# A change to a kernel

A Trainium2 kernel in raw Bass. Each change is traced through the code before it is run; then its result is given, and at the end why.

## The inputs

From the reference program:

~~~python
D_MODEL = 1024
BATCH = 1
SEQ = 256
DEPTH = 2
CHUNK = 64
Q_BLOCK = 128
N_GROUPS = 4
GROUP_WIDTH = D_MODEL // N_GROUPS
D_MIX = N_GROUPS * GROUP_WIDTH
HEAD_DIM = 64
N_HEADS_G = GROUP_WIDTH // HEAD_DIM
DIFF_D = HEAD_DIM // 2
Q_LORA = 256
KV_LORA = 128
QK_NOPE = 64
QK_ROPE = 32
V_HEAD = HEAD_DIM
ROPE_THETA = 10000.0
IDX_HEADS = 8
IDX_DIM = 32
TOPK_MAX = 256
BAND_CHUNKS = 8
REL_CLIP = 128
D_FF = 2816
N_EXPERTS = 8
TOP_K = 2
D_FF_EXPERT = 3584
N_DENSE = (DEPTH + 1) // 2
N_MOE = DEPTH // 2
EPS = 1e-6
IN_LAYOUT = (
    ('a_q', N_HEADS_G * 2 * DIFF_D), ('a_k', N_HEADS_G * 2 * DIFF_D), ('a_v', N_HEADS_G * 2 * DIFF_D),
    ('b_qd', Q_LORA), ('b_kvd', KV_LORA), ('b_kr', QK_ROPE),
    ('c_q', GROUP_WIDTH), ('c_k', GROUP_WIDTH), ('c_v', GROUP_WIDTH),
    ('c_qi', IDX_HEADS * IDX_DIM), ('c_ki', IDX_DIM), ('c_wi', IDX_HEADS),
    ('d_q', GROUP_WIDTH), ('d_k', GROUP_WIDTH), ('d_v', GROUP_WIDTH),
)
DEPTH_2 = 1
N_HEADS_NA = 8
GRID_W = 64
def setup_inputs(seed=0):
    out = dict(first_inputs(seed))
    for name, value in second_inputs(seed + 1).items():
        if name != "x":
            out[name + "_2"] = value
    return out
def setup_inputs(seed=0):
    import zlib
    import numpy as np
    out = dict(_drawn_inputs(seed))
    spreads = {}
    factors = {'mla_q_norm_g': 8.0, 'band_rel_bias': 2.978, 'ffn2_post_g_2': 3.524}
    for name, (base, spread) in spreads.items():
        noise = np.random.default_rng([zlib.crc32(name.encode()), seed]).standard_normal(out[name].shape)
        drawn = base * np.exp(spread * noise) if base else spread * noise
        out[name] = jnp.asarray(drawn.astype(out[name].dtype))
    for name, factor in factors.items():
        out[name] = (out[name] * factor).astype(out[name].dtype)
    return out
~~~

## The kernel

This version passes the check below. Parts that the changes do not touch are left out, as marked.

~~~python
import math
from contextlib import ExitStack
import concourse.bass as bass
import numpy as np
from concourse import mybir
F32 = mybir.dt.float32
F32R = mybir.dt.float32r
BF16 = mybir.dt.bfloat16
I32 = mybir.dt.int32
ALU = mybir.AluOpType
ACT = mybir.ActivationFunctionType
AX_X = mybir.AxisListType.X
P = 128
T = 256
NB = T // P
D = 1024
# ... lines 17 to 22 left out
LAYERS = 2
# ... lines 24 to 46 left out
MOE_CHUNK = OUT1_CHUNK + 4
# ... lines 48 to 59 left out
ADA_CHUNKS = LAYERS * 6 * 4
ADA_EARLY = 8
ADA_MID = 26
ADA_IN_B = 5
COL = {}
_at = 0
for _name, _n in (("mix_g", 16), ("ffn_g", 16), ("f1_g", 8), ("mp_g", 8), ("f2_g", 8), ("out_g", 8), ("ada_b", 96),
                  ("q_g", 4), ("kv_g", 2), ("c", 8)):
    COL[_name] = _at
    _at += _n
N_COLS = _at
# ... lines 71 to 78 left out
        self.kind, self.half, self.layer, self.gi = kind, half, layer, gi
# ... lines 80 to 82 left out
        self.kind, self.b, self.part, self.g, self.layer, self.su = kind, b, part, g, g.layer, su
# ... lines 84 to 86 left out
def attention_plan():
    groups, units = [], []
    count = {"su": 0, "bi": 0, "pu": 0, "fill": 0, "idx": 0, "comb": 0}
    def take(name):
        count[name] += 1
        return count[name] - 1
    for layer in range(LAYERS + 1):
        kinds = "ABCD" if layer < LAYERS else ["N0", "N1", "L0", "L1"]
        first = len(groups)
        for kind in kinds:
            groups.append(Group(kind[0], int(kind[1]) if len(kind) > 1 else 0, layer, len(groups)))
        for g in groups[first:]:
            g.fill0 = count["fill"]
            g.n_fills = {"A": 2, "B": 10, "C": 4, "D": 2, "N": 2, "L": 2}[g.kind]
            count["fill"] += g.n_fills
        for g in groups[first:]:
# ... lines 103 to 117 left out
GROUPS, UNITS = attention_plan()
# ... lines 119 to 129 left out
def piece_no(chunk, half=0):
# ... lines 131 to 154 left out
def program(nc, d):
    with ExitStack() as ctx:
# ... lines 157 to 173 left out
        gate_mix = sb("gate_mix", [P, D])
        gate_ffn = sb("gate_ffn", [P, D])
        Z = sb("Z", [P, Z_WORDS])
# ... lines 177 to 181 left out
        ident, ones = unit[:, 0:P], unit[:, P:2 * P]
        cols = sb("cols", [P, N_COLS])
        cossin = sb("cossin", [P, NB, 2, 16])
        gdiff = sb("gdiff", [P, LAYERS, HD])
        modc = sb("modc", [P, 32])
# ... lines 187 to 198 left out
        ps = ctx.enter_context(nc.psum_tensor("ps", [P, 8, 512], F32))
# ... lines 200 to 213 left out
        ada_acc = Z[:, 0:6 * D].rearrange("p (m n) -> p m n", m=6)
# ... lines 215 to 259 left out
        ada_half, ada_used = sem("ada_half"), sem("ada_used")
# ... lines 261 to 265 left out
        mod_ps, mod_ready, mod_cols = sem("mod_ps"), sem("mod_ready"), sem("mod_cols")
        sq_ready, xn_ready, xt_ps, xt_ready = (sem(n) for n in ("sq_ready", "xn_ready", "xt_ps", "xt_ready"))
        gemm_out = sem("gemm_out")
# ... lines 269 to 277 left out
        dve_chain, root_in, root_out, half_ready = (sem(n) for n in ("dve_chain", "root_in", "root_out", "half_ready"))
        moe_sems = []
        for sweep, tag in enumerate(("", "_overflow")):
# ... lines 281 to 283 left out
            if sweep == 0:
                m.update(full=full, hi_ready=hi_ready, lo_ready=lo_ready, piece_done=piece_done,
                         first=piece_no(MOE_CHUNK), freed=piece_no(MOE_CHUNK))
            else:
                m.update(full=full_o, lo_ready=lo_ready_o, hi_ready=sem("hi_ready_overflow"),
                         piece_done=sem("piece_done_overflow"), first=0, freed=SPLITS)
# ... lines 290 to 300 left out
        def _(sp):
            sp.dma_start(X[:, :, :], d["x"].rearrange("a (b p) n -> p (a b) n", p=P)).then_inc(x_in, 16)
            def load_chunks(first, count):
# ... lines 304 to 307 left out
                stream_turns(sp, count, 1, first, load)
# ... lines 309 to 333 left out
        def _(pool):
            def load_ada(a, turn=0):
                before = a - ADA_RING if a >= ADA_EARLY + ADA_RING else a - ADA_EARLY
                pool.wait_ge(ada_used, turn * ADA_RING + (before + 1))
                src = ada[bass.ds(turn * ADA_RING + a, 1)].rearrange("a p n -> (a p) n")
                pool.dma_start(ada_ring[:, a % ADA_RING, :], src).then_inc(ada_full[a % ADA_RING], 16)
            def load_adas(first, count):
                with pool.Fori(0, count // ADA_RING) as turn:
                    for a in range(first, first + ADA_RING):
# ... lines 343 to 358 left out
            load_adas(ADA_EARLY, ADA_RING)
            root(0, 2)
            us = units_of(0)
            for n, u in enumerate(us):
                if n == 0:
                    root(0, 4)
                    for a in range(ADA_EARLY, ADA_EARLY + ADA_IN_B):
                        load_ada(a + ADA_RING)
                a = ADA_EARLY + ADA_IN_B + n
# ... lines 368 to 370 left out
                    root(4, 8)
            root(0, 2)
            load_adas(ADA_RING + ADA_MID, ADA_CHUNKS - ADA_RING - ADA_MID)
            root(0, 2)
            attention_roots()
            pool.wait_ge(mod_ready, 12)
            pool.dma_start(Z[:, TRI_AT:TRI_AT + 2 * P], d["tri_iota"]).then_inc(late_in, 16)
            pool.dma_start(Z[:, RW_AT:RW_AT + 64], d["router"]).then_inc(late_in, 16)
            pool.dma_start(Z[:, LNM_AT:LNM_AT + 512], d["lnm"]).then_inc(late_in, 16)
            pool.dma_start(Z[:, NA_AT:NA_AT + 4096], d["na"]).then_inc(late_in, 16)
            pool.dma_start(Z[:, DIL_AT:DIL_AT + 4096], d["dil"]).then_inc(late_in, 16)
            root(0, 2)
            pool.dma_start(final_g, d["rows"][4:5, :].broadcast_to([P, D])).then_inc(rows_in, 16)
            pool.dma_start(f1_post_g, d["rows"][5:6, :].broadcast_to([P, D])).then_inc(rows_in, 16)
            pool.wait_ge(x_ready, 8)
            pool.dma_start(gate_mix[:, :], d["rows"][6:7, :].broadcast_to([P, D])).then_inc(rows_in2, 16)
            pool.dma_start(gate_ffn[:, :], d["rows"][7:8, :].broadcast_to([P, D])).then_inc(rows_in2, 16)
            for lo, hi in ((4, 6), (0, 2), (4, 6), (0, 2), (0, 4), (4, 6), (0, 2), (4, 6)):
                root(lo, hi)
        @block.tensor
        def _(pe):
            def mark(s):
                nc.tensor.matmul(ps[0:1, 7, 0:2], zero[:, 0:1], finite[:, 0:2], start=True, stop=True,
                                 skip_group_check=True).then_inc(s, 1)
            def transpose_x(t):
                for j in range(4):
                    for kt in (2 * j, 2 * j + 1):
                        for b in range(NB):
                            m = nc.tensor.transpose(ps[:, j, (kt % 2) * T + b * P:(kt % 2) * T + (b + 1) * P],
                                                    XN[:, b, kt * P:(kt + 1) * P], ident[:, :])
                    m.then_inc(xt_ps, 1)
            def product(out, xh, xl, at, n, last):
                slot, c = at
                wh, wl = WH[:, slot, c:c + 512], WL[:, slot, c:c + 512]
                nc.tensor.matmul(out, xh, wh, start=n, stop=False, skip_group_check=True)
                nc.tensor.matmul(out, xh, wl, start=False, stop=False, skip_group_check=True)
                return nc.tensor.matmul(out, xl, wh, start=False, stop=last, skip_group_check=True)
            def up_piece(chunk, half, turn, banks, pair):
                pe.wait_ge(lo_ready, turn * (2 * RING) + (piece_no(chunk, half) + 1))
                for b in range(NB):
                    for i in range(2):
                        kt = 2 * pair + i
                        xs = slice(b * P, (b + 1) * P)
# ... lines 414 to 421 stand in the diff
                    for pair in range(4):
                        up_piece(GEMM_CHUNK[g] + 2 * q + pair // 2, pair % 2, 0, banks, pair)
            def clear_y(banks):
                for j in banks:
                    nc.tensor.matmul(ps[:, j, :], zero[:, :], finite, start=True, stop=False,
                                     skip_group_check=True)
            def ffn(i):
                n0 = FFN_CHUNK[i]
                h0 = FF_STEPS * i
                clear_y(range(4))
                def turn_both():
                    for b in range(NB):
                        for f in range(2):
                            m = nc.tensor.transpose(ps[:, 6 + b, f * P:(f + 1) * P], hbuf[:, b, f * P:(f + 1) * P], ident[:, :])
                    m.then_inc(hT_ps, 1)
                def down_piece(chunk, f, turn, last):
                    pe.wait_ge(lo_ready, turn * (2 * RING) + (piece_no(chunk, f) + 1))
                    for b in range(NB):
                        for half in range(2):
                            m = product(ps[:, 2 * b + half, :], hTH[:, b, f, :], hTL[:, b, f, :],
                                        (piece_no(chunk, f) % SPLITS, half * 512), False, last and f == 1)
                    m.then_inc(piece_done, 1)
                for pair in range(4):
                    up_piece(n0 + pair // 2, pair % 2, 0, (4, 5), pair)
                def step(n, turn, s):
                    k = turn * 2 + (h0 + 1 + s)
                    for pair in range(4):
                        if pair == 0:
                            pe.wait_ge(h_ready, k)
                        up_piece(n + pair // 2, pair % 2, turn, (4, 5), pair)
                        if pair == 0:
                            turn_both()
                    pe.wait_ge(hT_ready, k)
                    for f in range(2):
                        down_piece(n + 2, f, turn, False)
                stream_turns(pe, FF_STEPS - 1, 3, n0 + 2, step)
                pe.wait_ge(h_ready, h0 + FF_STEPS)
                turn_both()
# ... lines 460 to 479 stand in the diff
                f = g.fill0
                def wanted(i):
                    return first <= i < end
                def begin(f):
                    if f >= 1:
                        pe.wait_ge(filled, f)
                def tiles(srcs):
                    for i, src in enumerate(srcs):
                        for b in range(NB):
                            a = src(b)
                            m = nc.tensor.transpose(ps[0:a.shape[-1], 7, i * T + b * P:i * T + (b + 1) * P], a, ident[:, :])
                    return m
                def pair(col):
                    return [lambda b, c=c: PROJ[:, b, c:c + P] for c in (col, col + P)]
                if g.kind in "AD" or g.kind in "NL":
                    base = {"A": (A_Q, A_K), "D": (D_Q, D_K)}.get(g.kind)
                    if base is None:
                        h0 = (8 if g.kind == "L" else 0) + 4 * g.half
                        base = (h0 * HD, D + h0 * HD)
                    for c in base:
                        begin(f)
                        tiles(pair(c)).then_inc(fill_ps, 1)
                        f += 1
                if g.kind == "C":
                    for c in (C_Q, C_K, C_QI):
                        begin(f)
                        tiles(pair(c)).then_inc(fill_ps, 1)
                        f += 1
                    begin(f)
                    pe.wait_ge(c_ready, g.layer + 1)
                    tiles([lambda b: PROJ[:, b, C_KIREP:C_KIREP + P]]).then_inc(fill_ps, 1)
                if g.kind == "B":
                    if wanted(0):
                        begin(f)
                        pe.wait_ge(latent_in, 32 * (g.layer + 1))
                        pe.wait_ge(b_normed, g.layer + 1)
                        tiles(pair(B_QD)).then_inc(fill_ps, 1)
                    if wanted(1):
                        begin(f + 1)
                        tiles([lambda b: PROJ[:, b, B_KVD:B_KVD + P]]).then_inc(fill_ps, 1)
                    for b in range(NB):
                        if wanted(2 + b):
# ... lines 522 to 603 left out
            def route():
# ... lines 605 to 613 left out
                nc.tensor.matmul(ps[:, 7, 8:16], ones[:, :], r_sel[:, 0, :], start=False, stop=True)
                nc.tensor.matmul(ps[:, 7, 16:24], ones[:, :], r_sel[:, 0, :], start=True, stop=False)
                nc.tensor.matmul(ps[:, 7, 16:24], ones[:, :], r_sel[:, 1, :], start=False, stop=True).then_inc(rank_ps, 1)
            def experts(m):
                def piece(local, half, turn, e_pieces):
                    pe.wait_ge(m["lo_ready"], turn * (2 * RING) + e_pieces + (m["first"] + 2 * local + half + 1))
# ... lines 620 to 639 left out
                def gather(number):
                    pe.wait_ge(m["psel"], number)
# ... lines 642 to 646 left out
                def scatter(number):
                    pe.wait_ge(m["ye_ready"], number)
# ... lines 649 to 652 left out
                        mm.then_inc(m["sc_ps"], 1)
                clear_y(range(2))
                if m["sweep"] == 1:
                    for _ in range(SPLITS):
                        mark(m["piece_done"])
                gather(1)
                with pe.Fori(0, EXPERTS) as e:
                    turn_e = e * (EX_CHUNKS // RING)
                    e_pieces = e * (2 * EX_CHUNKS)
                    k_e = e * EX_STEPS
                    pe.wait_ge(m["xg_ready"], e + 1)
                    ups(0, 0, 0, e_pieces, range(4))
                    scatter(e + 1)
                    ups(2, 1, 0, e_pieces, range(1))
                    pe.wait_ge(m["h_ready"], k_e + 1)
                    turn_h(0)
                    ups(2, 1, 0, e_pieces, range(1, 4))
                    pe.wait_ge(m["sc_added"], e * 2 + 2)
                    clear_y(range(2))
                    pe.wait_ge(m["hT_ready"], k_e + 1)
                    downs(4, 0, 0, e_pieces, False)
                    with pe.Fori(0, (EX_STEPS - 2) // 2) as t:
                        for par in range(2):
                            local = 5 + 3 * par
                            k = t * 2 + k_e + (2 + par)
                            ups(local, par, t, e_pieces, range(1))
                            pe.wait_ge(m["h_ready"], k)
                            turn_h(1 - par)
                            ups(local, par, t, e_pieces, range(1, 4))
                            pe.wait_ge(m["hT_ready"], k)
                            downs(local + 2, 1 - par, t, e_pieces, False)
                    pe.wait_ge(m["h_ready"], k_e + EX_STEPS)
                    turn_h(1)
                    pe.wait_ge(m["wsel"], e + 1)
                    for b in range(NB):
                        mm = nc.tensor.transpose(ps[:, 6, b * P:(b + 1) * P], WSEL[:, b, :], ident[:, :])
                    mm.then_inc(m["ct_ps"], 1)
                    gather(e + 2)
                    pe.wait_ge(m["hT_ready"], k_e + EX_STEPS)
                    downs(EX_CHUNKS - 1, 1, 0, e_pieces, True)
                scatter(EXPERTS + 1)
                pe.wait_ge(m["sc_added"], 2 * EXPERTS + 2)
# ... lines 695 to 702 stand in the diff
                gemm(2 * layer)
                pe.wait_ge(gemm_out, 2 * sum(GEMM_GROUPS[:2 * layer + 1]))
# ... lines 705 to 718 stand in the diff
                    ffn(0)
                else:
                    route()
                    experts(moe_sems[0])
                    pe.wait_ge(route_ready, 1)
                    over = pe.value_load(flag[0:1, 0:1], min_val=0, max_val=1)
                    with pe.If(over > 0):
                        experts(moe_sems[1])
            pe.wait_ge(xn_ready, 10)
            transpose_x(6)
            pe.wait_ge(xt_ready, 28)
            ffn(1)
            pe.wait_ge(xn_ready, 12)
            transpose_x(7)
            pe.wait_ge(xt_ready, 32)
            gemm(4)
            attention(2)
            pe.wait_ge(xn_ready, 14)
            transpose_x(8)
            pe.wait_ge(xt_ready, 36)
            gemm(5)
            pe.wait_ge(xn_ready, 16)
            transpose_x(9)
            pe.wait_ge(xt_ready, 40)
            ffn(2)
        @block.scalar
        def _(act):
            def loads(pairs, s):
                for dst, src in pairs:
                    act.dma_start(dst, src).then_inc(s, 16)
            loads([(cols[:, :], d["cols"])], cols_in)
            loads([(unit[:, :], d["unit"])], cols_in)
            act.wait_ge(cols_in, 32)
            act.activation(csilu[:, :], cols[:, COL["c"]:COL["c"] + KT], ACT.Silu).then_inc(csilu_ready, 1)
            act.wait_ge(ada_ahead[3], 16)
            loads([(lam_in, d["lam"].broadcast_to([P, 256]).rearrange("p (l n) -> p l n", l=LAYERS)),
                   (gate_mix[:, :], d["rows"][0:1, :].broadcast_to([P, D])),
                   (gate_ffn[:, :], d["rows"][1:2, :].broadcast_to([P, D])),
                   (gdiff[:, :, :].rearrange("p l n -> p (l n)"), d["gdiff"].broadcast_to([P, LAYERS * HD])),
                   (cossin[:, :, :, :].rearrange("p b c n -> p (b c n)"), d["cossin"]),
                   (alibi[:, :], d["alibi"]), (cmask[:, :], d["cmask"]), (band[:, :], d["band"][0])], const_in)
            def squares(t):
# ... lines 761 to 764 left out
                if t == 8:
                    for b in range(NB):
                        for half in range(2):
                            cs = slice(half * 512, (half + 1) * 512)
                            act.activation(YB[:, b, cs], XN[:, b, cs], ACT.Square,
# ... lines 770 to 784 left out
            def ahead_hi(first):
                for half in range(SPLITS):
                    split_hi(first + half // 2, half % 2)
# ... lines 788 to 834 left out
            def result_squares(src, number, s, count):
                for b in range(NB):
                    act.wait_ge(s, count - 1 + b)
                    act.activation(XN[:, b, :], src[:, b, :], ACT.Square,
                                   accum_out=ss[:, 4 + b:5 + b]).then_inc(res_sq, 1)
            def copy_fills(g, first, end):
                qk = QK[:, g.gi % 2, :]
                f = g.fill0
                def fill(f, dst, src, scale=1.0, last=True):
                    if not first <= f - g.fill0 < end:
# ... lines 845 to 857 left out
                if g.kind == "B":
                    for i, (c, w) in enumerate(((B_QD, 256), (B_KVD, 128)) if first == 0 else ()):
# ... lines 860 to 864 left out
                    for kt in range(2):
                        at = COL["q_g"] + 2 * g.layer + kt
                        fill(f, qk[:, kt * T:(kt + 1) * T], ps[:, 7, kt * T:(kt + 1) * T], cols[:, at:at + 1], kt == 1)
                    at = COL["kv_g"] + g.layer
                    fill(f + 1, qk[:, 512:768], ps[:, 7, 0:T], cols[:, at:at + 1])
# ... lines 870 to 875 left out
            def probabilities(u):
                par = u.su % 2
                if u.su >= 2:
                    name, number = release(UNITS[u.su - 2])
                    act.wait_ge({"idx": idx_added, "comb": combined, "pT": pT_ps}[name], number)
# ... lines 881 to 886 left out
                for h in range(4):
                    s = head_slot(h)
                    ins = act.activation(PR[:, par, s, 0:u.nk], src[:, s, 0:u.nk], ACT.Exp, bias=nmax[:, par, s:s + 1],
# ... lines 890 to 907 left out
            def route():
                act.wait_ge(route_max, 1)
                for b in range(NB):
                    act.activation(r_exp[:, b, :], r_logit[:, b, 0:8], ACT.Exp, bias=r_nv1[:, b:b + 1])
                    ins = act.activation(r_e2[:, b:b + 1], r_top[:, b, 1:2], ACT.Exp, bias=r_nv1[:, b:b + 1])
                ins.then_inc(route_exp, 1)
            def experts(m):
# ... lines 915 to 927 left out
                def gathered(number):
                    act.wait_ge(m["xg_ps"], number)
                    for j in range(KT):
                        ins = act.activation(XG[:, j, :], ps[:, 2 + j // 4, (j % 4) * P:(j % 4 + 1) * P], ACT.Identity,
                                             scale=xscale[:, j:j + 1], bias=modc[:, 16 + j:17 + j])
                    ins.then_inc(m["xg_full"], 1)
                    act.wait_ge(m["xg_full"], number)
# ... lines 935 to 974 left out
            for layer in range(LAYERS):
# ... lines 976 to 978 left out
                if layer == 1:
                    loads([(gate_ffn[:, :], d["rows"][3:4, :].broadcast_to([P, D]))], gates_in)
                else:
                    act.wait_ge(ada_used, ADA_EARLY)
# ... lines 983 to 1000 left out
                if layer == 0:
                    loads([(gate_mix[:, :], d["rows"][2:3, :].broadcast_to([P, D]))], gates_in)
# ... lines 1003 to 1012 left out
            ahead_hi(FFN_CHUNK[1])
            squares(6)
            xt_split_hi(6)
            ffn(1)
            result_squares(YB, 1, y_out, 4)
            ahead_hi(GEMM_CHUNK[4])
            squares(7)
            xt_split_hi(7)
            gemm_copy(4)
            attention(2)
            squares(8)
            ahead_hi(GEMM_CHUNK[5])
            xt_split_hi(8)
            gemm_copy(5)
            result_squares(YB, 2, gemm_out, 2 * sum(GEMM_GROUPS))
            ahead_hi(FFN_CHUNK[2])
            squares(9)
            xt_split_hi(9)
            ffn(2)
            result_squares(YB, 3, y_out, 6)
        @block.vector
        def _(dve):
            linked = [0]
            def link(ins):
                linked[0] += 1
                ins.then_inc(dve_chain, 1)
                dve.wait_ge(dve_chain, linked[0])
            def ada_step(a, turn=0, m6=None):
                q = a % 4
                acc = ada_acc[:, (a % 24) // 4, :] if m6 is None else ada_acc[:, bass.ds(m6, 1), :].rearrange("p a n -> p (a n)")
                if m6 is None and ADA_RING <= a < ADA_EARLY:
                    dve.wait_ge(ada_ahead[a - ADA_RING], 16)
                    w = ada_places[a - ADA_RING]
                else:
                    loads = (a if a < ADA_RING else a - len(ADA_AHEAD)) // ADA_RING + 1
                    dve.wait_ge(ada_full[a % ADA_RING], turn * (16 * 4 // ADA_RING) + 16 * loads)
                    w = ada_ring[:, a % ADA_RING, :]
                if q == 0:
                    nc.vector.tensor_scalar(acc, w[:, 0:D], csilu[:, 0:1], None, ALU.mult).then_inc(ada_half, 1)
                else:
                    dve.wait_ge(ada_used, turn * 4 + a)
                    nc.vector.scalar_tensor_tensor(acc, w[:, 0:D], csilu[:, 2 * q:2 * q + 1], acc, ALU.mult,
                                                   ALU.add).then_inc(ada_half, 1)
# ... lines 1056 to 1081 stand in the diff
                    ins = nc.vector.tensor_scalar(out, sums, 1.0 / width, EPS, ALU.mult, ALU.add)
                roots[0] += 1
                ins.then_inc(root_in, 1)
                dve.wait_ge(root_out, roots[0])
            def normalise(t):
                dve.wait_ge(sq_ready, SQUARES[t])
                if t == 8:
                    inverse_root((rstd[:, 0:4], ss[:, 0:4], 512))
                    for b in range(NB):
                        for half in range(2):
                            cs = slice(half * 512, (half + 1) * 512)
                            ins = nc.vector.tensor_scalar(XN[:, b, cs], XN[:, b, cs],
                                                          rstd[:, 2 * b + half:2 * b + half + 1], None, ALU.mult)
                        ins.then_inc(xn_ready, 1)
                else:
                    inverse_root((rstd[:, 0:2], ss[:, 0:2], D))
                    for b in range(NB):
                        nc.vector.tensor_scalar(XN[:, b, :], X[:, b, :], rstd[:, b:b + 1], None,
                                                ALU.mult).then_inc(xn_ready, 1)
            def copy_xt(t):
                gain = {6: "f1_g", 7: "mp_g", 8: "out_g", 9: "f2_g"}.get(t)
                for j in range(4):
                    dve.wait_ge(xt_ps, 4 * t + j + 1)
                    if t in (1, 4):
                        nc.vector.tensor_copy(XT[:, 2 * j:2 * j + 2, :].rearrange("p k n -> p (k n)"), ps[:, j, :]).then_inc(xt_full, 1)
                        continue
                    for kt in (2 * j, 2 * j + 1):
                        src = ps[:, j, (kt % 2) * T:(kt % 2 + 1) * T]
                        if gain:
                            at = COL[gain] + kt
                            ins = nc.vector.tensor_scalar(XT[:, kt, :], src, cols[:, at:at + 1], None, ALU.mult)
                        else:
                            sh = (0 if t % 3 == 0 else 16) + kt
                            ins = nc.vector.tensor_scalar(XT[:, kt, :], src, xscale[:, kt:kt + 1], modc[:, sh:sh + 1],
                                                          ALU.mult, ALU.add)
                    ins.then_inc(xt_ready if t == 5 else xt_full, 1)
                if t == 5:
                    return
                for j in range(4):
                    dve.wait_ge(xt_hi, 4 * SPLIT_NO[t] + j + 1)
                    ks = slice(2 * j, 2 * j + 2)
                    nc.vector.tensor_tensor(XTL[:, ks, :], XT[:, ks, :], XTH[:, ks, :].bitcast(F32),
                                            ALU.subtract).then_inc(xt_ready, 1)
# ... lines 1125 to 1135 left out
            def add_gated(gate, s, count):
                for b in range(NB):
                    dve.wait_ge(s, count - 1 + b)
                    link(nc.vector.tensor_tensor(YB[:, b, :], YB[:, b, :], gate[:, :], ALU.mult))
                    nc.vector.tensor_tensor(X[:, b, :], X[:, b, :], YB[:, b, :], ALU.add).then_inc(x_ready, 1)
            def add_normed(row, number, factor):
                dve.wait_ge(res_sq, 2 * number)
                inverse_root((rstd[:, 4:6], ss[:, 4:6], D))
                for b in range(NB):
                    link(nc.vector.scalar_tensor_tensor(YB[:, b, :], YB[:, b, :], rstd[:, 4 + b:5 + b], row,
                                                        ALU.mult, ALU.mult))
                    nc.vector.scalar_tensor_tensor(X[:, b, :], YB[:, b, :], factor, X[:, b, :], ALU.mult,
                                                   ALU.add).then_inc(x_ready, 1)
# ... lines 1149 to 1180 left out
            def bias_table(u):
                at = 0 if u.b == 0 else 512
                if u.kind in "AC":
                    return alibi[:, at:at + 4 * u.nk].rearrange("p (s k) -> p s k", s=4)
                if u.kind == "D":
                    return band[:, at:at + 4 * u.nk].rearrange("p (s k) -> p s k", s=4)
                if u.kind == "B":
                    at = 0 if u.b == 0 else 128
                    return cmask[:, at:at + u.nk].unsqueeze(1).broadcast_to([P, 4, u.nk])
                return (na_bias if u.kind == "N" else dil_bias)[:, u.b, u.g.half]
            def bias(u):
# ... lines 1192 to 1197 left out
                link(nc.vector.scalar_tensor_tensor(src, src, scale, bias_table(u), ALU.mult, ALU.add))
                if u.kind == "C":
                    link(nc.vector.tensor_tensor(src, src, SEL[u.b].unsqueeze(1).broadcast_to([P, 4, u.nk]), ALU.add))
                nc.vector.tensor_reduce(nmax[:, par, :], src, AX_X, ALU.max, negate=True).then_inc(biased, 1)
            def index_add(u):
# ... lines 1203 to 1205 left out
                for h in range(4):
                    src = PR[:, par, head_slot(h), 0:nk]
                    at = 0 if b == 0 else 128
                    prev = cmask[:, at:at + nk] if u.part == 0 and h == 0 else work[0]
                    ins = nc.vector.scalar_tensor_tensor(work[0], src, w16[:, b, 4 * u.part + h:4 * u.part + h + 1], prev,
                                                         ALU.mult, ALU.add)
                    if h < 3:
                        link(ins)
# ... lines 1214 to 1218 left out
                for r in range(N_SEL // 8):
                    link(nc.vector.max(top8[:, :], work[r % 2]))
                    link(nc.vector.match_replace(work[1 - r % 2], top8[:, :], work[r % 2], TAKEN))
                link(nc.vector.tensor_scalar(SEL[b], work[0], TAKEN / 1.5, MASK, ALU.is_gt, ALU.mult))
            def finish(u):
# ... lines 1224 to 1231 left out
                link(nc.vector.reciprocal(rden[:, par, :], den[:, par, :]))
                if u.comb is None:
                    return
                link(nc.vector.tensor_scalar(rden[:, par, :], rden[:, par, :], lamc[:, 4 + u.layer:5 + u.layer], None, ALU.mult))
# ... lines 1236 to 1239 left out
                link(ins)
                for h in range(4):
                    s = head_slot(h)
                    p0, p1 = PR[:, 1 - par, s, 0:u.nk], PR[:, par, s, 0:u.nk]
                    ins = nc.vector.scalar_tensor_tensor(p0, p1, rden[:, par, h:h + 1], p0, ALU.mult, ALU.add)
                ins.then_inc(combined, 1)
            def store(u):
# ... lines 1247 to 1255 left out
                link(nc.vector.tensor_copy(dst, src))
                link(nc.vector.tensor_tensor(sq, dst, dst, ALU.mult))
                link(nc.vector.tensor_reduce(rstd[:, 4:8], sq, AX_X, ALU.add))
                inverse_root((rstd[:, 4:8], rstd[:, 4:8], HD))
                link(nc.vector.tensor_tensor(dst, dst, rstd[:, 4:8].unsqueeze(2).broadcast_to([P, 4, HD]), ALU.mult))
                nc.vector.tensor_tensor(dst, dst, gdiff[:, u.layer, :].unsqueeze(1).broadcast_to([P, 4, HD]),
                                        ALU.mult).then_inc(mixed, 1)
            def rope(x, b):
# ... lines 1264 to 1270 left out
                link(nc.vector.tensor_tensor(TR[:, 3, 0:n], x2, cos, ALU.mult))
                nc.vector.tensor_tensor(x1, TR[:, 0, 0:n], TR[:, 1, 0:n], ALU.subtract)
                link(nc.vector.tensor_tensor(x2, TR[:, 2, 0:n], TR[:, 3, 0:n], ALU.add))
# ... lines 1274 to 1284 left out
            def prepare(g):
                if g.kind == "B":
# ... lines 1287 to 1293 left out
                    if g.layer == 0:
                        for a in range(ADA_EARLY, ADA_EARLY + ADA_IN_B):
# ... lines 1296 to 1304 left out
            def attention(layer):
                us = units_of(layer)
                dve.wait_ge(gemm_out, 2 * sum(GEMM_GROUPS[:2 * layer + 1]))
                bias(us[0])
                for n, u in enumerate(us):
# ... lines 1310 to 1313 left out
                    if n + 1 < len(us) and us[n + 1].kind != "I":
                        bias(us[n + 1])
                    finish(u)
                    if layer == 0 and ADA_EARLY + ADA_IN_B + n < ADA_MID:
                        ada_step(ADA_EARLY + ADA_IN_B + n)
# ... lines 1319 to 1321 left out
            def route():
# ... lines 1323 to 1325 left out
                link(nc.vector.memset(r_take, -3.0e38))
                dve.wait_ge(route_ps, 1)
                link(nc.vector.tensor_copy(r_logit[:, :, 0:8], ps[:, 7, 0:16].rearrange("p (b n) -> p b n", b=NB)))
                for b in range(NB):
                    ins = nc.vector.max(r_top[:, b, :], r_logit[:, b, 0:8])
                link(ins)
                nc.vector.tensor_scalar(r_nv1, r_top[:, :, 0:1].rearrange("p b a -> p (b a)"), -1.0, None, ALU.mult).then_inc(route_max, 1)
                link(nc.vector.tensor_copy(r_take[:, :, 0:2], r_top[:, :, 0:2]))
                for b in range(NB):
                    ins = nc.vector.match_replace(r_marked[:, b, :], r_take[:, b, :], r_logit[:, b, :], 3.0e38)
                link(ins)
                nc.vector.tensor_scalar(r_sel, r_marked[:, :, 0:8], 1.0e38, None, ALU.is_ge).then_inc(route_sel, 1)
                dve.wait_ge(route_exp, 1)
                link(nc.vector.tensor_scalar(r_den, r_e2, 1.0, None, ALU.add))
                link(nc.vector.reciprocal(r_den, r_den))
                dve.wait_ge(route_sel, 1)
                link(nc.vector.tensor_tensor(r_comb, r_exp, r_sel, ALU.mult))
                link(nc.vector.tensor_tensor(r_comb, r_comb, r_den.unsqueeze(2).broadcast_to([P, NB, 8]), ALU.mult))
                dve.wait_ge(rank_ps, 1)
                link(nc.vector.scalar_tensor_tensor(r_rank[:, :, 0:8], ps[:, 7, 0:16].rearrange("p (b n) -> p b n", b=NB), 1000.0,
                                                    r_sel, ALU.add, ALU.mult))
                link(nc.vector.tensor_scalar(r_rank[:, :, 0:8], r_rank[:, :, 0:8], -1000.0, None, ALU.add))
                link(nc.vector.tensor_reduce(r_cnt[0:1, :], ps[0:1, 7, 16:24], AX_X, ALU.max))
                link(nc.vector.memset(YB, 0.0))
                nc.vector.tensor_scalar(flag[:, :], r_cnt[0:1, :], float(P), None, ALU.is_gt).then_inc(route_ready, 1)
            def experts(m):
                def lo(local, half, turn, e_pieces):
                    raw, slot = expert_piece(local, half)
                    dve.wait_ge(m["hi_ready"], turn * (2 * RING) + e_pieces + (m["first"] + 2 * local + half + 1))
# ... lines 1355 to 1365 left out
                def gathered_lo(number):
                    dve.wait_ge(m["xg_hi"], number)
                    nc.vector.tensor_tensor(XGL, XG, XGH.bitcast(F32), ALU.subtract).then_inc(m["xg_ready"], 1)
                def take_rank(column):
                    return nc.vector.tensor_scalar(r_rk, r_rank[:, :, column].rearrange("p b a -> p (b a)"),
                                                   -float(P) * m["sweep"], None, ALU.add)
# ... lines 1372 to 1375 left out
                def add_scattered(number):
                    for b in range(NB):
                        dve.wait_ge(m["sc_ps"], number + b)
                        nc.vector.tensor_tensor(YB[:, b, :], YB[:, b, :],
                                                ps[:, 2 - 2 * b:4 - 2 * b, :].rearrange("p j n -> p (j n)"),
                                                ALU.add).then_inc(m["sc_added"], 1)
# ... lines 1382 to 1402 left out
                    nc.vector.tensor_copy(r_cb, r_comb[:, :, bass.ds(e, 1)].rearrange("p b a -> p (b a)")).then_inc(m["sel_copied"], 1)
                    dve.wait_ge(m["sel_copied"], e + 2)
                    for b in range(NB):
                        ins = nc.vector.tensor_scalar(WSEL[:, b, :], PSEL[:, b, :], r_cb[:, b:b + 1], None, ALU.mult)
                    ins.then_inc(m["wsel"], 1)
                    dve.wait_ge(m["wsel"], e + 1)
                    select()
                    with dve.Fori(0, (EX_STEPS - 2) // 2) as t:
                        for par in range(2):
                            local = 5 + 3 * par
                            k = t * 2 + k_e + (2 + par)
                            for pair in range(4):
                                lo(local + pair // 2, pair % 2, t, e_pieces)
                                if pair == 0:
                                    h_product(1 - par, k)
                            hT_low(1 - par, k)
                            for half in range(2):
                                lo(local + 2, half, t, e_pieces)
                    for half in range(2):
                        lo(EX_CHUNKS - 1, half, 0, e_pieces)
                        if half == 0:
                            h_product(1, k_e + EX_STEPS)
                    hT_low(1, k_e + EX_STEPS)
                    gathered_lo(e + 2)
                add_scattered(2 * EXPERTS + 1)
            def lambdas():
                dve.wait_ge(const_in, 16 * N_CONST)
                v = lam_in.rearrange("p l (i a n) -> p l i a n", i=2, a=2)
                for l in range(LAYERS):
                    for i in range(2):
                        link(nc.vector.tensor_tensor(lam_pr[:, l, 32 * i:32 * (i + 1)], v[:, l, i, 0, :], v[:, l, i, 1, :], ALU.mult))
                nc.vector.tensor_reduce(lamc[:, 4:8], lam_pr[:, :, :].rearrange("p l (i n) -> p (l i) n", i=2), AX_X,
                                        ALU.add).then_inc(lam_exp_in, 1)
                dve.wait_ge(lam_exp_out, 1)
                for l in range(LAYERS):
                    lam_init = 0.8 - 0.6 * math.exp(-0.3 * l)
                    link(nc.vector.tensor_tensor(lamc[:, 4 + l:5 + l], lamc[:, 2 * l + 1:2 * l + 2], lamc[:, 2 * l:2 * l + 1],
                                                 ALU.subtract))
                    link(nc.vector.tensor_scalar(lamc[:, 4 + l:5 + l], lamc[:, 4 + l:5 + l], -lam_init, None, ALU.add))
                    link(nc.vector.tensor_scalar(gdiff[:, l, :], gdiff[:, l, :], 1.0 - lam_init, None, ALU.mult))
            nc.vector.memset(zero[:, :], 0.0).then_inc(zero_ready, 1)
            dve.wait_ge(csilu_ready, 1)
            for a in range(ADA_EARLY):
# ... lines 1446 to 1452 stand in the diff
                ahead_lo(GEMM_CHUNK[2 * layer] + 1)
                gemm_lo(2 * layer)
                if layer == 0:
                    lambdas()
                attention(layer)
                if layer == 1:
# ... lines 1459 to 1471 stand in the diff
                copy_xt(3 * layer + 2)
                if layer == 0:
                    ahead_lo(FFN_CHUNK[0] + 1)
                    ffn(0)
                    add_gated(gate_ffn, y_out, 2)
                else:
                    route()
                    experts(moe_sems[0])
                    dve.wait_ge(route_ready, 1)
                    over = dve.value_load(flag[0:1, 0:1], min_val=0, max_val=1)
                    with dve.If(over > 0):
                        experts(moe_sems[1])
                        dve.wait_ge(moe_sems[1]["sc_added"], 2 * EXPERTS + 2)
                    add_gated(gate_ffn, moe_sems[0]["sc_added"], 2 * EXPERTS + 2)
            dve.wait_ge(res_sq, 2)
            dve.wait_ge(rows_in, 32)
            inverse_root((rstd[:, 4:6], ss[:, 4:6], D))
            for b in range(NB):
                nc.vector.scalar_tensor_tensor(X[:, b, :], X[:, b, :], rstd[:, 4 + b:5 + b], final_g, ALU.mult,
                                               ALU.mult).then_inc(x_ready, 1)
            ahead_lo(FFN_CHUNK[1])
            normalise(6)
            copy_xt(6)
            ahead_lo(FFN_CHUNK[1] + 1)
            for b in range(NB):
                for g in range(2):
                    link(nc.vector.tensor_tensor(dil_bias[:, b, g], dil_bias[:, b, g],
                                                 lnm[:, b, :].unsqueeze(1).broadcast_to([P, 4, T]), ALU.add))
            ffn(1)
            add_normed(f1_post_g, 2, 0.5)
            ahead_lo(GEMM_CHUNK[4])
            normalise(7)
            copy_xt(7)
            ahead_lo(GEMM_CHUNK[4] + 1)
            gemm_lo(4)
            attention(2)
            normalise(8)
            ahead_lo(GEMM_CHUNK[5])
            copy_xt(8)
            ahead_lo(GEMM_CHUNK[5] + 1)
            gemm_lo(5)
            dve.wait_ge(rows_in2, 32)
            add_normed(gate_mix[:, :], 3, 1.0)
# ... lines 1515 to 1519 left out
            add_normed(gate_ffn[:, :], 4, 0.5)
# ... lines 1521 to 1543 left out
def arrays_of(i):
# ... lines 1545 to 1577 left out
    ada = i["ada_w"].reshape(LAYERS, 4, 2, P, 6, D).transpose(0, 4, 1, 3, 2, 5).reshape(ADA_CHUNKS, P, CHW)
    cols = np.concatenate([columns(v) for v in (
# ... lines 1580 to 1585 left out
    out = dict(
        x=i["x"], stream=stream, ada=ada, cols=cols, rows=rows,
        lam=i["diff_lambda"].reshape(1, 256), gdiff=i["diff_norm_g"].reshape(1, 128),
        unit=np.concatenate([np.eye(P), np.ones((P, P))], axis=1), cossin=cossin,
# ... lines 1590 to 1605 left out
~~~

## The check

Each version is built for the chip and then run in the instruction-level simulator with its race detector on. The run must end, and the outputs must be finite and agree with the reference within bounds. A version can fail by a data race, a semaphore race, a deadlock, NaN or inf, wrong values, a read of memory that it has not written, or a refusal by the build. The simulator fills memory that was never written with NaN and refuses most reads of bytes that still belong to an earlier tile.

## Change 1, to the kernel above

~~~diff
--- before.py
+++ after.py
@@ -414,8 +414,16 @@
                         m = product(ps[:, banks[b], :], XTH[:, kt, xs], XTL[:, kt, xs],
                                     (piece_no(chunk, half) % SPLITS, i * 512), kt == 0, kt == KT - 1)
                 m.then_inc(piece_done, 1)
+            def gate_modulation(layer):
+                pe.wait_ge(ada_used, (24, ADA_CHUNKS)[layer])
+                for half in range(2):
+                    mod_row(2, half, half)
+                mod_columns(3, 2, 2, (24, ADA_CHUNKS)[layer])
+                mod_row(5, 0, 3)
             def gemm(g):
                 for q in range(GEMM_GROUPS[g]):
+                    if g in (1, 3) and q == 1:
+                        gate_modulation(g // 2)
                     if q >= 2:
                         pe.wait_ge(gemm_out, 2 * sum(GEMM_GROUPS[:g]) + 2 * (q - 1))
                     banks = [4 + 2 * (q % 2) + b for b in range(NB)]
@@ -460,20 +468,16 @@
                 pe.wait_ge(hT_ready, h0 + FF_STEPS)
                 for f in range(2):
                     down_piece(n0 + FF_CHUNKS - 1, f, 0, True)
-            def mod_columns(first, count, fills_before, ada_needed):
+            def mod_columns(first, count, bank, ada_needed):
                 pe.wait_ge(ada_used, ada_needed)
-                if fills_before:
-                    pe.wait_ge(mod_ready, fills_before)
                 for i, m6 in enumerate(range(first, first + count)):
                     for j in range(KT):
                         c = i * KT + j
-                        m = nc.tensor.matmul(ps[:, 6, c:c + 1], ada_acc[:, m6, j * P:(j + 1) * P], ones[:, 0:1],
+                        m = nc.tensor.matmul(ps[:, bank, c:c + 1], ada_acc[:, m6, j * P:(j + 1) * P], ones[:, 0:1],
                                              start=True, stop=True)
                 m.then_inc(mod_ps, 1)
-            def mod_rows(m6, fills_before):
-                for half in range(2):
-                    pe.wait_ge(mod_ready, fills_before + half)
-                    nc.tensor.matmul(ps[:, 6, :], ones[:, :], ada_acc[:, m6, half * 512:(half + 1) * 512],
+            def mod_row(m6, half, bank):
+                    nc.tensor.matmul(ps[:, bank, :], ones[:, :], ada_acc[:, m6, half * 512:(half + 1) * 512],
                                      start=True, stop=True).then_inc(mod_ps, 1)
             def fills(g, first, end):
                 qk = QK[:, g.gi % 2, :]
@@ -695,8 +699,7 @@
             pe.wait_ge(zero_ready, 1)
             pe.wait_ge(cols_in, 32)
             for layer in range(LAYERS):
-                chunks = (24, ADA_CHUNKS)[layer]
-                mod_columns(0, 2, 6 * layer, (ADA_EARLY, ADA_CHUNKS)[layer])
+                mod_columns(0, 2, 6, (ADA_EARLY, ADA_CHUNKS)[layer])
                 pe.wait_ge(xn_ready, 2 * NORM_NO[3 * layer])
                 transpose_x(3 * layer)
                 pe.wait_ge(xt_ready, 4 * (3 * layer + 1))
@@ -705,14 +708,12 @@
                 attention(layer)
                 pe.wait_ge(mixed, pu_end(layer))
                 transpose_x(3 * layer + 1)
-                pe.wait_ge(ada_used, chunks)
-                mod_rows(2, 6 * layer + 1)
-                mod_columns(3, 2, 6 * layer + 3, chunks)
-                mod_rows(5, 6 * layer + 4)
-                pe.wait_ge(mod_ready, 6 * (layer + 1))
                 pe.wait_ge(xt_ready, 4 * (3 * layer + 2))
                 gemm(2 * layer + 1)
+                pe.wait_ge(mod_ready, 6 * layer + 2)
+                mod_row(5, 1, 0)
                 pe.wait_ge(xn_ready, 2 * NORM_NO[3 * layer + 2])
+                pe.wait_ge(mod_ready, 6 * (layer + 1))
                 transpose_x(3 * layer + 2)
                 pe.wait_ge(xt_ready, 4 * (3 * layer + 3))
                 if layer == 0:
@@ -1056,26 +1057,23 @@
                 dve.wait_ge(ada_half, turn * 4 + (a + 1))
                 nc.vector.scalar_tensor_tensor(acc, w[:, D:2 * D], csilu[:, 2 * q + 1:2 * q + 2], acc, ALU.mult,
                                                ALU.add).then_inc(ada_used, 1)
-            def mod_columns_add(first, layer, number):
+            def mod_columns(first, layer, number, bank):
                 dve.wait_ge(mod_ps, number)
                 at = COL["ada_b"] + 48 * layer + 8 * first
                 to = 0 if first == 0 else 16
-                link(nc.vector.tensor_tensor(modc[:, to:to + 16], ps[:, 6, 0:16], cols[:, at:at + 16], ALU.add))
-                g = COL["mix_g" if first == 0 else "ffn_g"] + 8 * layer
-                return to, g
-            def mod_columns(first, layer, number):
-                to, g = mod_columns_add(first, layer, number)
-                nc.vector.tensor_copy(ps[0:1, 6, 0:1], modc[0:1, 0:1]).then_inc(mod_ready, 1)
+                nc.vector.tensor_tensor(modc[:, to:to + 16], ps[:, bank, 0:16], cols[:, at:at + 16],
+                                        ALU.add).then_inc(mod_ready, 1)
+                dve.wait_ge(mod_ready, number)
             def set_xscale(first, layer):
                 to = 0 if first == 0 else 16
                 g = COL["mix_g" if first == 0 else "ffn_g"] + 8 * layer
                 link(nc.vector.scalar_tensor_tensor(xscale[:, :], modc[:, to + 8:to + 16], 1.0, cols[:, g:g + 8],
                                                     ALU.add, ALU.mult))
-            def mod_rows(gate, bias, number):
+            def mod_rows(gate, bias, number, banks):
                 for half in range(2):
                     dve.wait_ge(mod_ps, number + half)
                     cs = slice(half * 512, (half + 1) * 512)
-                    nc.vector.tensor_tensor(gate[:, cs], ps[:, 6, :], bias[:, cs], ALU.add).then_inc(mod_ready, 1)
+                    nc.vector.tensor_tensor(gate[:, cs], ps[:, banks[half], :], bias[:, cs], ALU.add).then_inc(mod_ready, 1)
             roots = [0]
             def inverse_root(*parts):
                 for out, sums, width in parts:
@@ -1446,7 +1444,7 @@
                 ada_step(a)
             for layer in range(LAYERS):
                 ahead_lo(GEMM_CHUNK[2 * layer])
-                mod_columns(0, layer, 1 + 6 * layer)
+                mod_columns(0, layer, 1 + 6 * layer, 6)
                 set_xscale(0, layer)
                 normalise(3 * layer)
                 copy_xt(3 * layer)
@@ -1459,13 +1457,13 @@
                     dve.wait_ge(gates_in, 32)
                 ahead_lo(GEMM_CHUNK[2 * layer + 1])
                 copy_xt(3 * layer + 1)
-                mod_rows(gate_mix, gate_mix, 6 * layer + 2)
-                mod_columns(3, layer, 6 * layer + 4)
-                mod_rows(gate_ffn, gate_ffn, 6 * layer + 5)
                 ahead_lo(GEMM_CHUNK[2 * layer + 1] + 1)
                 gemm_lo(2 * layer + 1)
+                mod_rows(gate_mix, gate_mix, 6 * layer + 2, (0, 1))
                 add_gated(gate_mix, gemm_out, 2 * sum(GEMM_GROUPS[:2 * layer + 2]))
+                mod_columns(3, layer, 6 * layer + 4, 2)
                 set_xscale(3, layer)
+                mod_rows(gate_ffn, gate_ffn, 6 * layer + 5, (3, 0))
                 if layer == 0:
                     ahead_lo(FFN_CHUNK[0])
                 normalise(3 * layer + 2)
~~~

### Trace

1. Hunks, in order.
- PE gains `gate_modulation(layer)`: row 2 into banks 0 and 1, columns 3-4 into bank 2, first half of row 5 into bank 3. It is called inside `gemm(1)` and `gemm(3)` at q == 1.
- PE `mod_columns` takes a bank and loses its `mod_ready` wait. `mod_rows` becomes `mod_row(m6, half, bank)`, also without a wait.
- PE layer head: `mod_columns(0, 2, 6, ...)`.
- PE after attention: the block of modulation matmuls and its waits goes. After the gemm come `wait_ge(mod_ready, 6*layer+2)`, `mod_row(5, 1, 0)`, and a wait for 6*(layer+1) before `transpose_x`.
- DVE `mod_columns`: one add with `then_inc(mod_ready, 1)` and a self wait. The link and the copy into `ps[0:1, 6, 0:1]` go. `mod_rows` takes banks.
- DVE first call passes bank 6.
- DVE order is now `gemm_lo`, `mod_rows(gate_mix)`, `add_gated(gate_mix)`, `mod_columns(3)`, `set_xscale`, `mod_rows(gate_ffn)`, `normalise`.

2. `mod_ps` and `mod_ready` counts, layer 0. PE raises `mod_ps` to 1 (columns 0), 2 and 3 (row 2), 4 (columns 3), 5 (row 5 half 0), 6 (row 5 half 1). DVE waits for 1, then 2 and 3, then 4, then 5 and 6. DVE raises `mod_ready` to 1, 2, 3, 4, 5, 6 in the same order, and its self waits ask for 1 and 4. In layer 1 everything is 6 higher: 7, 8, 9, 10, 11, 12. All increments of each semaphore come from one engine. The numbers agree.

3. Can PE and DVE block each other? PE's last row waits for `mod_ready` 2. DVE gives that after `gemm_lo` once `mod_ps` is 2, which PE reached at q == 1. The pieces before that need only `lo_ready`, from `ahead_lo` and `gemm_lo`, both placed before `mod_rows`. `add_gated` waits for `gemm_out`, which does not depend on PE's row 5 half 1. PE's final wait for 6 needs DVE's last `mod_rows`, whose `mod_ps` 6 is already issued by then. No cycle is seen.

4. Banks in `gate_modulation`. `gemm(1)` comes after `wait_ge(xt_ready, 8)`. The copies `XT <- ps[:, j, :]` from banks 0-3 precede `xt_full`, and DVE issues the `xt_ready` subtractions after them and after `xt_hi`. Banks 0-3 are thus read out. The gemm uses `4 + 2*(q % 2) + b`: 4, 5 for q = 0 and 6, 7 for q = 1. A projection of 1024 columns in 512-column banks has two groups, which fits q == 1 existing. The accumulation groups are in other banks, so no `first_mm` clears another group's bits.

5. Bank 0 again: `mod_row(5, 1, 0)` waits for `mod_ready` 6*layer+2, the increment on DVE's read of bank 0 for the first half of `gate_mix`. That closes the overwrite. `transpose_x(3*layer+2)` then waits for 6*(layer+1), after the reads of banks 1, 2, 3 and 0.

6. Bank 6 at the layer head lost its wait. In layer 0 the next writer of bank 6 is the gemm, after `xn_ready`, which DVE raises after its self wait in `mod_columns`. In layer 1 the preceding users of bank 6 are the hT transposes of `ffn(0)`, and PE waits for `hT_ready` before its last downs. Closed.

7. `ada_acc` lives longer now: rows 2-5 are read during the gemm. In attention of layer 0 the steps stop below `ADA_MID` = 26, so a = 24 and 25 write only index (a % 24)//4 = 0. That index was read by `mod_columns(0)`. Further steps have their Pool loads after the root of `normalise(2)`, and DVE has by then waited for `mod_ps` 6. Pool writes the `ada_acc` part of Z only after `mod_ready` 12. Both close.

8. Does `modc` reach `set_xscale`? The add into `modc` carries `mod_ready`, and `dve.wait_ge(mod_ready, number)` follows with the exact count, so the read is ordered.

9. Does `gate_mix` reach `add_gated`? The writer is `nc.vector.tensor_tensor(gate[:, cs], ps[:, banks[half], :], bias[:, cs], ALU.add).then_inc(mod_ready, 1)`, for columns 0-511 and then 512-1023. The next DVE lines are `dve.wait_ge(s, count - 1 + b)` with s = `gemm_out`, then `tensor_tensor(YB[:, b, :], YB[:, b, :], gate[:, :], ALU.mult)` over all 1024 columns. Nothing here waits for `mod_ready` 3, and neither row write is wrapped in `link`.
In the old order, `mod_columns_add` followed with a `link`, a wait on a later DVE instruction's completion, and much more came before the read. The diff removed both separations.

10. Could the `gemm_out` wait carry the order indirectly? It is raised when the gemm result has been copied out of banks 4-7. PE's matmuls of q = 1 wait for `lo_ready` and issue after `gate_modulation`; neither waits for `mod_ready`. The only PE wait on `mod_ready` in this stretch is after `gemm(2*layer+1)`, and it asks for 6*layer+2, the first half only. The body of `gemm_copy` is left out, but the diff changes no ACT line and nothing printed shows it waiting for the gate rows. So `gemm_out` can reach its count while the write of `gate_mix[:, 512:1024]` is still in DVE's pipeline.

11. Does DVE's own queue order suffice? The Trainium skill, in the VectorE page's DRAIN warning, states that a same-engine read after write with no semaphore between consecutive ops can read stale data, a tail of the just-written tile included. A semaphore wait that does not cover the writer is no cure. The kernel keeps this discipline elsewhere: `link` between the YB product and the X add, `ada_half` between the two halves of a step, the new self wait in `mod_columns`. The second half of `gate_mix` is written by the instruction immediately before the read, so this pair is unordered in both layers.

12. `gate_ffn` by contrast: after its rows come `inverse_root` inside `normalise`, with a wait on `root_out` for a later DVE instruction, and a whole FFN. Ordered.

13. Weighing. Counts, banks and lifetimes hold. The one fault is the unlinked write of `gate_mix` followed by its read in `add_gated`, first met in layer 0. It depends on no data and should be reported by the race detector before any value is compared. The residual doubt is an unseen wait in the ACT copy. The forecast is a data race on `gate_mix`.

Verdict before the run: it fails with a data race (chance of passing: 8 in 100).

### Result

The version failed with a data race.

~~~text
RaceCondition: Single-core race (core 0)
READ(gate_mix) without proper synchronization with prior op WRITE(gate_mix) which is DVE instruction #279, but this READ is only synchronized with DVE instructions through #278.
Prior Instruction I-6600 : DVE TensorTensor wait:S[mod_ps]>=2 out=[dt.float32@gate_mix_set:[[1024, 128], [1, 512]]] in=[dt.float32@ps_set:[[4096, 128], [1, 512]], dt.float32@gate_mix_set:[[1024, 128], [1, 512]]] op=AluOpType.add  update:S[mod_ready]++1
Current Instruction I-6604 : DVE TensorTensor wait:S[gemm_out]>=15 out=[dt.float32@arena_set+8448:[[14592, 128], [1, 1024]]] in=[dt.float32@arena_set+8448:[[14592, 128], [1, 1024]], dt.float32@gate_mix_set:[[1024, 128], [1, 1024]]] op=AluOpType.mult  update:S[dve_chain]++1
~~~

## Trying a fix

Step 9 found it. I-6600, with `mod_ps>=2`, is `mod_rows` writing columns 0-511 of `gate_mix` as #279. I-6604, with `gemm_out>=15`, reads all 1024 in `add_gated`, covered through #278. A wait ending `mod_rows` covers both halves and likewise guards `gate_ffn`.

~~~diff
--- before.py
+++ after.py
@@ -1075,4 +1075,5 @@
                     cs = slice(half * 512, (half + 1) * 512)
                     nc.vector.tensor_tensor(gate[:, cs], ps[:, banks[half], :], bias[:, cs], ALU.add).then_inc(mod_ready, 1)
+                dve.wait_ge(mod_ready, number + 1)
             roots = [0]
             def inverse_root(*parts):
~~~

The row halves raise `mod_ready` to `number` and `number + 1`, so the new wait asks for 3 and 6 in layer 0, 9 and 12 in layer 1. The matmuls behind those counts never wait for anything later on DVE, so no deadlock should follow. The remaining risk is a second fault that the early stop hid, likely in the longer life of `ada_acc` or a reused bank; the printed waits appear to cover both. Chance of passing: 88 in 100.

The patched version passed the check.

The run confirms that the wait ending `mod_rows` removes the race and uncovers no second fault; the patched version was not run on a chip. It cures the fault and keeps the new placement. The wait after the `gate_ffn` rows is likely spare and was not tested alone. Moving `mod_columns(3, ...)` ahead of `add_gated` could also serve, untested.

## Why change 1 failed

The VectorE page of the Trainium skill gives the rule: queue order does not make a read after write safe. Before, a `link` in `mod_columns_add` and PE's wait for `mod_ready` 6*(layer+1) ahead of the gemm ordered these lines. Harm on a chip is unclear: the stale reads measured there had no op in between; here half 0 has one, and half 1 is read after 512 other columns.

The trace in hindsight. Step 9 decided it: "Nothing here waits for `mod_ready` 3, and neither row write is wrapped in `link`." It leaves out PE's wait for all six increments ahead of the gemm, a lost protection. Steps 10 and 11 dwell on the second half, while the check reported the first; both were unordered. Step 10 rested on the left-out `gemm_copy`, and the failing run settles that doubt: `gemm_out` does not cover the write. Step 7 rested partly on left-out Pool and DVE lines, and step 4 inferred two groups from the width. Step 7 is also wrong that all further steps have their Pool loads after the root of `normalise(2)`: `load_adas(ADA_RING + ADA_MID, ...)` begins `ADA_RING` chunks past `ADA_MID`, so the loads for the chunks between come earlier. Those loads fill `ada_ring`; `ada_acc` is written by the DVE steps, whose place after `ADA_MID` is in left-out lines. The passing run reported nothing against the banks, the counts or the `ada_acc` lifetimes. Step 12 held `gate_ffn` ordered; the patched version adds a wait there, so no run tests that step alone.

To carry over. When a change to raw Bass code moves a VectorE write closer to its VectorE reader, or moves or removes a wait between them on any engine, check that an explicit VectorE drain stands between them, or that some wait before the read covers the writer's own increment or one on a later DVE compute instruction, directly or through another engine.
